# A change to a kernel

A Trainium2 kernel in raw Bass. Each change is traced through the code before it is run; then its result is given, and at the end why.

## The inputs

From the reference program:

~~~python
D_MODEL = 1024
BATCH = 1
SEQ = 256
DEPTH = 2
CHUNK = 64
N_A_LAYERS = DEPTH // 2
N_B_LAYERS = DEPTH - N_A_LAYERS
GMLP_BLOCK = 128
GMLP_WIDTH = D_MODEL
GMLP_GROUPS = 8
GMLP_GROUP_DIM = GMLP_WIDTH // GMLP_GROUPS
N_HEADS = 16
HEAD_DIM = D_MODEL // N_HEADS
LEFT_CHUNKS = 8
BAND = (LEFT_CHUNKS + 1) * CHUNK
PAD = LEFT_CHUNKS * CHUNK
REL_CLIP = 128
REL_SIZE = 2 * REL_CLIP + 1
D_FF = ((8 * D_MODEL // 3 + 127) // 128) * 128
CONV_WIDTH = 3
EPS = 1e-6
NEG_INF = -1e30
HEAD_DIM_2 = 64
N_HEADS_2 = D_MODEL // HEAD_DIM_2
FOX_HEADS = N_HEADS_2 // 2
SWA_HEADS = N_HEADS_2 - FOX_HEADS
SWA_KV_HEADS = max(1, SWA_HEADS // 4)
SWA_WINDOW = 128
Q_BLOCK = 128
DSA_HEADS = N_HEADS_2
DSA_KV_HEADS = max(1, DSA_HEADS // 4)
IDX_HEADS = 8
IDX_DIM = 64
DSA_TOPK_MAX = 256
D_FF_2 = 2816
N_EXPERTS = 8
TOP_K = 2
D_FF_EXPERT = 1408
ROPE_THETA = 10000.0
NORM_EPS = 1e-6
N_EVEN = (DEPTH + 1) // 2
N_ODD = DEPTH // 2
EVEN_IN = sum(EVEN_SPLITS)
ODD_IN = sum(ODD_SPLITS)
def setup_inputs(seed=0):
    out = dict(first_inputs(seed))
    for name, value in second_inputs(seed + 1).items():
        if name != "x":
            out[name + "_2"] = value
    return out
def setup_inputs(seed=0):
    import zlib
    import numpy as np
    out = dict(_drawn_inputs(seed))
    spreads = {}
    factors = {'a_v_norm_g': 3.639,
     'a_b_s': 3.695,
     'kv_norm_g': 4.077,
     'b_norm_g': 8.0,
     'f_conv_b': 3.828,
     'e_norm_mix_2': 3.711,
     'e_sinks_2': 6.449,
     'o_norm_mix_2': 3.004,
     'o_router_b_2': 20.397,
     'o_norm_ffn_2': 3.457}
    for name, (base, spread) in spreads.items():
        noise = np.random.default_rng([zlib.crc32(name.encode()), seed]).standard_normal(out[name].shape)
        drawn = base * np.exp(spread * noise) if base else spread * noise
        out[name] = __import__('jax').numpy.asarray(drawn.astype(out[name].dtype))
    for name, factor in factors.items():
        out[name] = (out[name] * factor).astype(out[name].dtype)
    return out
~~~

## The kernel

This version passes the check below. Parts that the changes do not touch are left out, as marked.

~~~python
from contextlib import ExitStack
import concourse.bass as bass
from concourse import mybir
F32 = mybir.dt.float32
F32R = mybir.dt.float32r
I32 = mybir.dt.int32
U32 = mybir.dt.uint32
ALU = mybir.AluOpType
ACT = mybir.ActivationFunctionType
AXX = mybir.AxisListType.X
P = 128
D = 1024
S = 256
NT = S // P
KT = D // P
DH = 64
NH = D // DH
FF = 2816
FK = FF // P
# ... lines 20 to 28 left out
EXP = 18
# ... lines 30 to 32 left out
E_IN = 2312
O_IN = 2120
E_ORDER = (3, 4, 0, 1, 2)
G_ORDER = (2, 3, 0, 1)
O_ORDER = (3, 4, 0, 1, 2)
TOPK = S // 4
# ... lines 39 to 52 left out
C_GA, C_GKV, C_GB, C_GF0, C_GF1, C_GEM, C_GEF, C_GOM, C_GOF = (KT * n for n in range(9))
C_CW = 9 * KT
C_CB = C_CW + 2 * 3 * 2 * FK
C_BS = C_CB + 2 * 2 * FK
C_AB = C_BS + KT
C_END = C_AB + 2 * 6 * KT
# ... lines 59 to 62 left out
def slots_of(kt, w):
    if kt * w <= SLOT:
        return [kt]
    return ([kt % 4] if kt % 4 else []) + [4] * (kt // 4)
ADA = 24
FIRST = [2, 2, 4]
class Plan:
    def __init__(self):
        self.width, self.kind, self.q, self.at, self.qat, self.ada = [], [], [], {}, {}, []
        self.nq = 0
        def add(widths, behind=()):
            for i, w in enumerate(widths):
                self.kind.append("w")
                self.width.append(w)
                self.q.append(self.nq)
                self.nq += 1
                if i in behind:
                    self.kind.append("a")
                    self.width.append(SLOT)
                    self.q.append(None)
                    self.ada.append((len(self.kind) - 1, *divmod(len(self.ada), ADA)))
        def begin(name):
            self.at[name], self.qat[name] = len(self.kind), self.nq
        def proj(name, n, order=None, kt=KT, behind=(), first=None):
            begin(name)
            parts = [slots_of(kt, w) for _, w in chunks_of(n, order)]
            if first:
                parts[0] = first
            add([k * w for (_, w), ks in zip(chunks_of(n, order), parts) for k in ks], behind)
# ... lines 92 to 112 stand in the diff
        for _ in range(NE):
            expert()
        begin("more")
        expert()
        begin("end")
        self.s_of = [s for s, q in enumerate(self.q) if q is not None]
class Tally:
    def __init__(self):
        self.n, self.per, self.i = {}, {}, None
    def up(self, name, k=1):
        self.n[name] = self.n.get(name, 0) + k
        return self(name)
    def __call__(self, name, less=0):
        v = self.n.get(name, 0) - less
        return v if self.i is None or not self.per.get(name) else self.i * self.per[name] + v
    def loop(self, i, **per):
        self.i, self.per, self.start = i, per, dict(self.n)
    def end(self, turns):
        for k in set(self.n) | set(self.per):
            made = self.n.get(k, 0) - self.start.get(k, 0)
            assert made == self.per.get(k, 0), (k, made)
            self.n[k] = self.n.get(k, 0) + made * (turns - 1)
        self.i = None
def build_program(nc, x_in, cols_in, rows_in, c_in, vg_in, fg1_in, fg_in, pos_in, ws_in, toep_in, rw_in, stream_in, out):
    PL = Plan()
    AT, QAT = PL.at, PL.qat
    ctx = ExitStack()
    with ctx:
        def sb(name, shape, dt=F32):
            return ctx.enter_context(nc.sbuf_tensor(name, shape, dt))
        sems = {}
        def sem(name):
            if name not in sems:
                sems[name] = ctx.enter_context(nc.semaphore(name))
# ... lines 147 to 154 stand in the diff
            pass
        raw = sb("raw", [P, RAW, SLOT])
        whi = sb("whi", [P, SPL, SLOT], F32R)
        gates = sb("gates", [P, 2, D])
        ident = sb("ident", [P, P])
        ones = sb("ones", [P, P])
        tri = sb("tri", [P, P])
        causal = sb("causal", [P, S])
        window = sb("window", [P, S])
        cols = sb("cols", [P, C_END])
        rows = sb("rows", [P, R_END])
        rw = sb("rw", [P, KT, NE])
# ... lines 167 to 172 stand in the diff
        posi = sb("posi", [P, NT], I32)
        ps = ctx.enter_context(nc.psum_tensor("ps", [P, 8, 512], F32))
        comb = sb("comb", [P, NT, NE])
        member = sb("member", [P, NT, NE])
        place = sb("place", [P, NT, 2 * NE])
        count = sb("count", [1, NE + 1], I32)
        iotai = sb("iotai", [P, P], I32)
        iota = sb("iota", [P, P])
        mx8 = sb("mx8", [P, NT, 8])
        ix8 = sb("ix8", [P, NT, 8], U32)
        idxf = sb("idxf", [P, NT, 8])
        g2 = sb("g2", [P, NT, 4])
# ... lines 185 to 194 stand in the diff
        xT_c = tok[:, 2 * NT * D:3 * NT * D].rearrange("p (k s) -> p k s", k=KT)
        ab = tok[:, 2048:3072].rearrange("p (t c) -> p t c", t=NT)
        conv = tok[:, 3072:4096].rearrange("p (f s) -> p f s", f=4)
        sg = tok[:, 4096:4608].rearrange("p (f s) -> p f s", f=2)
        bias = af[:, 0:NH * S].rearrange("p (h k) -> p h k", h=NH)
        two_of = lambda x: x.rearrange("p (e k) -> p e k", e=2)
        sm_0, sm_1 = two_of(af[:, 4096:4864]), two_of(af[:, 4864:5632])
        SM_C, PT_C = (sm_0, sm_1, two_of(lf[:, 4096:4864])), (two_of(tok[:, 1024:1792]), two_of(tok[:, 2048:2816]))
        SM_E, PT_E = (sm_0, sm_1, two_of(af[:, 1280:2048])), (two_of(tok[:, 5376:6144]), two_of(tok[:, E_W:E_W + 768]))
        SM_O, PT_O = (sm_0, sm_1, two_of(tok[:, 0:768])), (two_of(tok[:, 5376:6144]), two_of(tok[:, O_IN:O_IN + 768]))
        qT = lf[:, 0:2048].rearrange("p (k s) -> p k s", k=KT)
        kT = lf[:, 2048:4096].rearrange("p (k s) -> p k s", k=KT)
        fqT = lf[0:DF, 0:2048].rearrange("p (h s) -> p h s", h=8)
        fkT = lf[0:DF, 2048:4096].rearrange("p (h s) -> p h s", h=8)
        sqT = lf[:, 4096:5120].rearrange("p (k s) -> p k s", k=4)
        skT = lf[:, 5120:5632].rearrange("p (k s) -> p k s", k=2)
        iqT = lf[:, 4096:5120].rearrange("p (k s) -> p k s", k=4)
        ikT = lf[:, 5120:5376]
        rot = af[:, 0:4 * NT * DH // 2].rearrange("p (n f) -> p n f", n=4)
        ws = lf[:, 0:1024].rearrange("p (g j) -> p g j", g=KT)
        wsT = lf[:, 1024:2048].rearrange("p (g i) -> p g i", g=KT)
        vg = lf[:, 2048:3072]
        xT_b = lf[:, 0:2048].rearrange("p (k s) -> p k s", k=KT)
        kd = af[:, 0:1024].rearrange("p (t j c d) -> p t j c d", t=NT, j=4, c=2)
        ikd = af[:, 1024:1280].rearrange("p (t c d) -> p t c d", t=NT, c=2)
        rt = [af[:, 1280 + n * 640:1280 + (n + 1) * 640] for n in range(4)]
        lgf = af[:, 3840:3920].rearrange("p (n t h) -> p n t h", n=5, t=NT)
        rt_o = (tok[:, NT * O_IN:NT * O_IN + 1152], af[:, 1280:2432])
        score = af[:, 2432:2944].rearrange("p (t k) -> p t k", t=NT)
        left = af[:, 2944:3456].rearrange("p (t k) -> p t k", t=NT)
        relu = af[:, 3456:4480].rearrange("p (b k) -> p b k", b=4)
        gt = af[:, 3968:4480].rearrange("p (t k) -> p t k", t=NT)
        eq = af[:, 4480:4992].rearrange("p (t k) -> p t k", t=NT)
        dsab = score
        rws = af[:, 0:KT * NE].rearrange("p (k e) -> p k e", k=KT)
        rt_add = st[:, 48:48 + NE]
        macc = TB
        xg = tok[:, 0:KT * P].rearrange("p (k s) -> p k s", k=KT)
        xt = tok[:, 4608:5632]
        thi = alo[:, FE // P:FE // P + 8, :].rearrange("p (t k) s -> p t (k s)", t=NT)
        tlo = ahi[:, FE // P + 1:FE // P + 9, :].rearrange("p (t k) s -> p t (k s)", t=NT)
        sgx = tok[:, 4096:4352]
        abx = tok[:, KT * P:KT * P + W].rearrange("p (b c) -> p b c", b=2)
        G = ahi[:, FE // P + 9, :].rearrange("p (t j) -> p t j", t=NT)
        GT = ahi[:, FE // P, :].rearrange("p (t i) -> p t i", t=NT)
        yhi, ylo = xhi[:, :, P:S], xlo[:, :, P:S]
        yg = tok[:, 4608:5632]
        rt_logit = st[:, 32:48].rearrange("p (t e) -> p t e", t=NT)
        def pair(n, w=W):
            return ps[:, 2 * n:2 * n + 2, 0:w]
        def trb(b):
            return ps[:, 6 + b, :].rearrange("p (k s) -> p k s", k=2)
        block = ctx.enter_context(nc.Block())
        def head(q, k, v, mask, h):
            return dict(q=q, k=k, v=v, mask=mask, h=h)
        half = lambda x, hh, k: x[hh % 2 * DH:(hh % 2 + 1) * DH, k]
        CHUNKED = [head(half(qT, hh, hh // 2), half(kT, hh, hh // 2), TC[:, :, hh * DH:(hh + 1) * DH],
                        lambda t, hh=hh: bias[:, hh, S - (t + 1) * P:S], hh) for hh in range(NH)]
        EVEN = ([head(half(sqT, hh, hh // 2), half(skT, hh, hh // 4), te[:, :, E_SV + hh // 4 * DH:E_SV + (hh // 4 + 1) * DH],
                      lambda t: window[:, S - (t + 1) * P:S], hh) for hh in range(8)]
                + [head(fqT[:, hh], fkT[:, hh], te[:, :, E_FV + hh * DH:E_FV + (hh + 1) * DH],
                        lambda t: causal[:, S - (t + 1) * P:S], 8 + hh) for hh in range(8)])
        ODD = [head(half(qT, hh, hh // 2), half(kT, hh, hh // 4), to[:, :, 1280 + hh // 4 * DH:1280 + (hh // 4 + 1) * DH],
                    lambda t: dsab[:, t, 0:(t + 1) * P], hh) for hh in range(NH)]
# ... lines 259 to 265 stand in the diff
            eng.wait_ge(sem("lo_done"), PL.s_of[q] + 1 if i is None else i * per + (PL.s_of[q] + 1))
        @block.sync
        def _(sp):
            for t in range(NT):
                sp.dma_start(h[:, t, :], x_in[0, t * P:(t + 1) * P, :]).then_inc(sem(f"x_landed{t}"), 16)
            def load(s, i=None, src=None):
                if s >= RAW:
                    if PL.kind[s - RAW] == "a":
                        sp.wait_ge(sem("lo_done"), s - RAW + 1)
                    else:
                        done = PL.q[s - RAW] + 1
                        sp.wait_ge(sem("w_used"), done if i is None else i * EXP + done)
                w = PL.width[s]
                src = s if src is None else src
                at = stream_in[src, :, 0:w] if i is None else stream_in[bass.ds(i * EXP + src, 1), :, 0:w].rearrange("o p n -> p (o n)")
                sp.dma_start(raw[:, s % RAW, 0:w], at).then_inc(sem(f"landed{s % RAW}"), 16)
            for s in range(AT["moe"]):
                load(s)
                if s == 2:
# ... lines 285 to 292 stand in the diff
                for j in range(EXP):
                    load(AT["moe"] + j, i)
            sp.wait_ge(sem("counted"), 1)
            most = sp.value_load(count[0:1, NE:NE + 1])
            with sp.If(most > P):
                with sp.Fori(0, NE) as i:
                    n = sp.value_load(count[0:1, bass.ds(i, 1)])
                    with sp.If(n > P):
                        for j in range(EXP):
                            load(AT["more"] + j, i, src=AT["moe"] + j)
                    with sp.Else():
                        step = 16 * (EXP // RAW)
                        for s in range(AT["more"], AT["more"] + RAW):
                            sp.wait_ge(sem(f"landed{s % RAW}"), i * step + 16 * (s // RAW))
                            sp.sem_inc(sem(f"landed{s % RAW}"), step)
            for n in range(2):
                for t, done in enumerate(("out_first", "out_second")):
                    c = slice(n * W, (n + 1) * W)
                    sp.wait_ge(sem(done), n + 1)
                    sp.dma_start(out[0, t * P:(t + 1) * P, c], TA[:, t, c]).then_inc(sem("stored"), 16)
            sp.wait_ge(sem("stored"), 2 * 16 * NT)
        @block.gpsimd
        def _(g):
# ... lines 316 to 325 left out
            g.affine_select(out=causal[:, P:S], in_=causal[:, P:S], compare_op=ALU.is_ge, fill=NEG, base=0,
                            pattern=[[-1, P]], channel_multiplier=1).then_inc(sem("consts"), 1)
            g.affine_select(out=window[:, P:S], in_=window[:, P:S], compare_op=ALU.is_ge, fill=NEG, base=0,
# ... lines 329 to 335 left out
            g.memset(bias[0:DH, :, P + DH:S], NEG).then_inc(sem("bias_ready"), 1)
            g.wait_ge(sem("h_added"), 7 * NT)
            g.dma_start(gates[:, 0, :], fg_in.to_broadcast([P, D])).then_inc(sem("fg_landed"), 16)
        @block.tensor
        def _(pe):
# ... lines 341 to 348 left out
            def product(width, kt, xh, xl, at_slot=None, early=False, mid=None, after=None, parts=None):
# ... lines 350 to 354 left out
                parts = parts or slots_of(kt, width)
                for j, n in enumerate(parts):
# ... lines 357 to 363 left out
                    for t in range(NT):
                        for k in range(n):
                            kk = k0 + k
                            last = mm3(ps[:, 2 * pr_ + t, 0:width], xh[:, kk, t * P:(t + 1) * P], xl[:, kk, t * P:(t + 1) * P],
                                       wh[:, k, :], wl[:, k, :], kk == 0, kk == kt - 1)
                        if early and j == len(parts) - 1 and t == 0:
# ... lines 370 to 377 left out
            def proj(width, early=False, mid=None, after=None):
                def second_half(j, k):
                    if k > 4 and late_x[0]:
                        pe.wait_ge(sem("x_ready"), T.up("x_ready", 2))
                        late_x[0] = False
                product(width, KT, xhi, xlo, at_slot=second_half, early=early, mid=mid, after=after)
            def down(kt, late, after=None):
# ... lines 385 to 391 left out
                product(W, kt, ahi, alo, at_slot=hidden_ready)
                product(W, kt, ahi, alo, early=True, after=after)
# ... lines 394 to 422 left out
            def normed_product(src, after=None):
                pr_ = chunk_n[0] % 2
                chunk_n[0] += 1
                def idle(n):
                    for _ in range(n):
                        pe.matmul(ps[:, 2 * pr_, 0:S], tri[:, :], causal[:, :], start=True, stop=True)
# ... lines 429 to 474 left out
            def transposes(n, i=None):
                pe.wait_ge(sem("tok_ready"), T.up("tok_ready"))
                pe.wait_ge(sem("tr_free"), T("tr"))
                for f in range(n):
                    for t in range(NT):
                        last = pe.transpose(ps[:, 6 + f // 2, (f % 2) * S + t * P:(f % 2) * S + (t + 1) * P],
# ... lines 481 to 498 left out
                return mid
            def gated_ffn(n_tr, mid=None, after=None, normed=False):
                n = FK // 2
                if normed:
                    normed_product(TA, gate_blocks(0, 1, 0))
                    proj(W, after=gate_blocks(0, 1, 1))
                    transposes(n_tr)
                else:
                    x_ready()
                for j in range(2 if normed else 0, n):
                    proj(W, mid=None if j else mid)
                    if j:
                        transposes(n_tr)
                down(FK, lambda: transposes(n_tr), after)
            def gate_blocks(layer, g, hf, at=1):
# ... lines 514 to 521 stand in the diff
                            c = 4 * hf + k
                            m = pe.transpose(ps[:, 5, k * P:(k + 1) * P], gcol[:, layer, g, c:c + 1].to_broadcast([P, P]), ident[:, :])
                        m.then_inc(sem("gates_psum"), 1)
                return after
            def scores(units, p):
                b, sc = T.n.get("att", 0), chunk_n[0] % 2
                if p >= 2:
                    pe.wait_ge(sem("att_m"), 2 * (b + p - 1))
                for t in range(NT):
                    for e in range(2):
                        a = units[2 * p + e]
                        m = pe.matmul(ps[:, (4 if p % 2 else 2 * sc) + e, parts(t)], a["q"][:, t * P:(t + 1) * P],
                                      a["k"][:, 0:(t + 1) * P], start=True, stop=True)
                m.then_inc(sem("att_s"), 1)
            def first_scores(units):
# ... lines 537 to 539 left out
            def attention(units, sm, pT, after=None, mid=None, between=lambda: None):
# ... lines 541 to 553 left out
                def values(p):
# ... lines 555 to 560 left out
                    for kk in range(NT):
                        for e in range(2):
                            o = ps[e * DH:(e + 1) * DH, 2 * (1 - sc) + g % 2, p % 2 * S + kk * P:(p % 2 + 1) * S]
                            m = pe.matmul(o, units[2 * p + e]["v"][:, kk, :], pT[p % 2][:, e, kk * S:kk * P + S],
# ... lines 565 to 583 left out
                product(W, KT, xhi, xlo, early=True, after=after, mid=mid)
# ... lines 585 to 602 left out
            def spatial(j):
                if j == 0:
# ... lines 605 to 607 left out
                    for g in range(KT):
                        pe.matmul(ps[:, (0, 1, 4, 5)[g // 2], (g % 2) * S:(g % 2 + 1) * S].rearrange("p (t c) -> p t c", t=NT),
                                  wsT[:, g, :], TB[:, :, g * P:(g + 1) * P], start=True, stop=True).then_inc(sem("spatial"), 1)
            def gated(r, at):
                def mid(j):
                    if j == at:
# ... lines 614 to 620 left out
            proj(W, early=True, after=lead(2))
# ... lines 622 to 647 left out
            width = [w for _, w in chunks_of(E_IN, E_ORDER)]
# ... lines 649 to 721 left out
            def route_shift(j):
                lead(2)(j)
                if j == 0:
                    pe.wait_ge(sem("rw_landed"), 16)
                    for k in range(KT):
                        m = pe.matmul(ps[:, 4, NE:2 * NE], shf2[:, 1, 1, k:k + 1].to_broadcast([P, P]), rw[:, k, :],
# ... lines 728 to 737 left out
            def keep_on(n):
                for _ in range(n):
                    pe.matmul(ps[:, 2 * (chunk_n[0] % 2), 0:S], tri[:, :], causal[:, :], start=True, stop=True)
# ... lines 741 to 816 left out
            def out_of(i, first=False, turn_next=False):
                if not first:
                    pe.wait_ge(sem("y_added"), T("x_y"))
                for j in range(6):
# ... lines 821 to 828 left out
                    for k in range(2 * j, min(2 * j + 2, FE // P)):
                        for n in range(2):
                            a = (k - 2 * j) * D + n * W
                            m = mm3(ps[:, 3 + n, :], ahi[:, k, 0:P], alo[:, k, 0:P], whi[:, s % SPL, a:a + W],
# ... lines 833 to 885 left out
        def _(act):
            T = Tally()
            act.dma_start(posi[:, :], pos_in).then_inc(sem("rows_landed"), 16)
            act.dma_start(rows[:, :], rows_in.to_broadcast([P, R_END])).then_inc(sem("rows_landed"), 16)
            act.dma_start(cols[:, :], cols_in).then_inc(sem("cols_landed"), 16)
# ... lines 891 to 953 left out
            def residual(kt=KT):
                for _ in range(2):
                    used[0] += len(slots_of(kt, W))
# ... lines 957 to 959 left out
            def residual_then(gain, kt=KT):
                used[0] += len(slots_of(kt, W))
                split(used[0] + AHEAD)
                next_pair()
                used[0] += len(slots_of(kt, W))
# ... lines 965 to 974 left out
            def residual_normed(kt, layer, part, gained=False):
                slots = len(slots_of(kt, W))
# ... lines 977 to 981 left out
                split(used[0] + (1 if kt > KT else 2))
                next_pair()
                def square(t, hf):
                    c = slice(hf * W, (hf + 1) * W)
                    act.activation(TA[:, t, c], h[:, t, c], ACT.Square, accum_out=st[:, 8 * hf + t:8 * hf + t + 1]).then_inc(sem("sq"), 1)
                    if gained:
                        act.wait_ge(sem("hg"), T.up("hg"))
                        junk = gates[:, 1, 0:W] if t and hf else TC[:, t, c]
# ... lines 990 to 995 left out
                for t in range(NT):
# ... lines 997 to 1004 left out
                    for k in range(4, KT):
                        m = act.activation(xT_c[:, k, t * P:(t + 1) * P], ps[:, 7, (k - 4) * P:(k - 3) * P], ACT.Identity,
                                           scale=scl2[:, layer, part, k:k + 1], bias=shf2[:, layer, part, k:k + 1])
                    m.then_inc(sem("tr_free"), 1)
            def conv_ffn(layer):
                n = FK // 2
                cw = C_CW + layer * 3 * 2 * FK
                cb = C_CB + layer * 2 * FK
                def evac(first=False):
                    chunk()
                    if not first:
                        act.wait_ge(sem("tr"), T("tr", -1))
                    by_tile(ab, next_pair(), ACT.Copy).then_inc(sem("tok_ready"), 1)
                def convolve(j, between=lambda: None):
                    act.wait_ge(sem("tr"), T.up("tr"))
                    act.wait_ge(sem("conv_used"), T("conv_used"))
                    for f in range(4):
                        c = (f % 2) + (f // 2) * FK + 2 * j
                        sc, bi = cols[:, cw + 4 * FK + c:cw + 4 * FK + c + 1], cols[:, cb + c:cb + c + 1]
                        m = act.activation(conv[:, f, :], ps[:, 6 + f // 2, (f % 2) * S:(f % 2 + 1) * S], ACT.Identity,
                                           scale=sc, bias=bi)
                    m.then_inc(sem("conv_a"), 1)
                    between()
# ... lines 1028 to 1036 stand in the diff
                    convolve(j, (lambda: split(used[0] + LEAD)) if j == n - 2 else lambda: None)
                split(used[0] + LEAD + 1)
                convolve(n - 1, lambda: split(used[0] + LEAD + 2))
            def evac_gated(m):
                chunk()
                if T.n.get("sg_used", 0):
                    act.wait_ge(sem("sg_used"), T("sg_used"))
                act.activation(sg[:, :, 0:m], next_pair(2 * m)[:, :, m:2 * m], ACT.Silu).then_inc(sem("silu"), 1)
                T.up("sg_used")
            def gated_ffn():
                n = FK // 2
                for j in range(n):
                    evac_gated(256)
                    if j < 2:
                        take_gate(1, j)
# ... lines 1052 to 1096 left out
            for r in range(2):
                tail(xT_c, cols[:, C_GA:C_GA + KT], rounds=(r,))
                split(r + 1)
            tail(xT_c, cols[:, C_GA:C_GA + KT], rounds=(2,))
            split(3)
            tail(xT_c, cols[:, C_GA:C_GA + KT], rounds=(3,))
            stats(h, False)
            act.wait_ge(sem("rinv"), T.up("rinv", NT))
            for n in range(4):
                dst = (TB if n < 2 else TA)[:, :, (n % 2) * W:(n % 2 + 1) * W]
                if n == 3:
                    split(used[0] + 2 + AHEAD)
                    tail(xT_c, rounds=(0, 1))
                take_scaled(dst, ACT.Gelu_apprx_tanh, 2 if n else len(FIRST))
                T.up("acc")
# ... lines 1112 to 1117 stand in the diff
                        act.activation(table[:, :, :].rearrange("p t f -> p (t f)"), rot[:, k, :], ACT.Sin).then_inc(sem("tables"), 1)
                    act.wait_ge(sem("acc_free"), 2)
                    stats(TB, False)
            tail(xT_c, rounds=(2, 3))
            residual_then(cols[:, C_GF0:C_GF0 + KT])
            conv_ffn(0)
            residual_then(cols[:, C_GKV:C_GKV + KT], FK)
            take_scaled(TB[:, :, 0:W])
            tail(xT_b, cols[:, C_GB:C_GB + KT], rounds=(0, 1))
            take_scaled(TB[:, :, W:D])
            tail(xT_b, cols[:, C_GB:C_GB + KT], rounds=(2, 3))
            keys = lambda r: copies([kT[:, 2 * r:2 * r + 2, :]], first=r)
            queries = lambda r: copies([qT[:, 2 * r:2 * r + 2, :]], scale=DH ** -0.5, first=r)
            take_scaled(TC[:, :, 0:W])
# ... lines 1132 to 1146 left out
            residual_then(cols[:, C_GF1:C_GF1 + KT])
            conv_ffn(1)
            def take_gate(g, hf):
                act.wait_ge(sem("gates_psum"), T.up("gates_psum"))
                act.activation(gates[:, g, hf * W:(hf + 1) * W], ps[:, 5, :], ACT.Copy).then_inc(sem("gates_ready"), 1)
            residual_normed(FK, 0, 0, gained=True)
# ... lines 1153 to 1181 left out
            residual_normed(FK, 1, 0)
# ... lines 1183 to 1253 left out
            def take_gathered(between=lambda: None):
                for b in range(2):
# ... lines 1256 to 1258 left out
                    for k in range(4):
                        kk = 4 * b + k
                        m = act.activation(xg[:, kk, :], ps[:, 5 + 2 * b, k * P:(k + 1) * P], ACT.Identity,
                                           scale=scl2[:, 1, 1, kk:kk + 1], bias=shf2[:, 1, 1, kk:kk + 1])
                    m.then_inc(sem("xg"), 1)
            def silu(j, i):
# ... lines 1265 to 1269 left out
                act.activation(sgx[:, 0:m], ps[:, (2, 0, 1)[j % 3], m:2 * m], ACT.Silu).then_inc(sem("x_silu"), 1)
                T.up("x_sg")
            def places():
                act.wait_ge(sem("gt_psum"), T.up("x_gt"))
                act.activation(GT, ps[:, 2, 0:S].rearrange("p (t i) -> p t i", t=NT), ACT.Copy).then_inc(sem("gt_copied"), 1)
            def hi_of(j):
                f = 2 if j < 5 else 1
                act.wait_ge(sem("x_tr"), T.up("x_tr"))
                act.activation(ahi[:, 2 * j:2 * j + f, 0:P], ps[:, 6, 0:f * P].rearrange("p (f s) -> p f s", f=f), ACT.Copy)\
# ... lines 1279 to 1294 left out
            def expert(i, first=False, last=False):
                act.activation(st[:, 30:31], ones[:, 0:1], ACT.Silu)
# ... lines 1297 to 1319 left out
            assert pos[0] == used[0] == QAT["more"]
# ... lines 1321 to 1357 left out
        def _(dve):
# ... lines 1359 to 1365 left out
            seen = [0]
# ... lines 1367 to 1371 left out
                    w = PL.width[s]
                    dve.wait_ge(sem("hi_done"), q + 1 if i is None else i * per + (q + 1))
                    dve.tensor_tensor(low(q)[:, 0:w], raw[:, s % RAW, 0:w], whi[:, q % SPL, 0:w].bitcast(F32),
                                      ALU.subtract).then_inc(sem("lo_done"), 1)
                    if s + 1 < len(PL.kind) and PL.kind[s + 1] == "a":
                        modulate(s + 1)
            def modulate(s):
                at, layer, n = PL.ada[seen[0]]
                assert at == s
                if seen[0] == 0:
                    dve.wait_ge(sem("cs"), 1)
                seen[0] += 1
                dve.wait_ge(sem(f"landed{s % RAW}"), 16 * (s // RAW + 1))
                for b in range(2):
                    blk = 2 * n + b
# ... lines 1387 to 1402 stand in the diff
                split(used[0] + AHEAD)
                if wait:
                    dve.wait_ge(sem("w_used"), used[0])
            def moments():
                for t in range(NT):
                    dve.wait_ge(sem("sq"), T.up("sq"))
                    dve.tensor_scalar(st[:, 2 + t:3 + t], st[:, t:t + 1], 1.0 / D, EPS, ALU.mult, ALU.add).then_inc(sem("ms"), 1)
            def inverses():
                for t in range(NT):
                    dve.wait_ge(sem("rms"), T.up("rms"))
                    dve.reciprocal(st[:, 6 + t:7 + t], st[:, 4 + t:5 + t]).then_inc(sem("rinv"), 1)
            def normalise(src, dst, gain=None, name="xn"):
                moments()
                for t in range(NT):
                    dve.wait_ge(sem("rms"), T.up("rms"))
# ... lines 1418 to 1440 left out
            def add_h(pr_, n, t, gate=None):
# ... lines 1442 to 1445 left out
                link(dve.tensor_tensor(tmp, ps[:, 2 * pr_ + t, :], gates[:, gate, n * W:(n + 1) * W], ALU.mult))
                return dve.tensor_tensor(hs, tmp, hs, ALU.add)
            def residual(gate=None, kt=KT, lead=False):
                slots = len(slots_of(kt, W))
# ... lines 1450 to 1468 left out
            def residual_normed(kt, gate, layer, part, gained=False):
                slots = len(slots_of(kt, W))
                def gain(t, n):
                    c = slice(n * W, (n + 1) * W)
                    dve.tensor_tensor(TB[:, t, c], h[:, t, c], gates[:, 0, c], ALU.mult).then_inc(sem("hg"), 1)
# ... lines 1474 to 1501 left out
                def halves(t, hf):
                    x = xT_c[:, 4 * hf:4 * hf + 4, t * P:(t + 1) * P]
                    hi, lo = (y[:, 4 * hf:4 * hf + 4, t * P:(t + 1) * P] for y in (xhi, xlo))
                    link(dve.tensor_copy(hi, x))
                    dve.tensor_tensor(lo, x, hi.bitcast(F32), ALU.subtract).then_inc(sem("x_ready"), 1)
                def first_blocks(t):
                    dve.wait_ge(sem("tr_first"), T.up("tr_first"))
                    for k in range(4):
                        m = dve.tensor_scalar(xT_c[:, k, t * P:(t + 1) * P], ps[:, 6, k * P:(k + 1) * P], scl2[:, layer, part, k:k + 1],
                                              shf2[:, layer, part, k:k + 1], ALU.mult, ALU.add)
                    link(m)
                    halves(t, 0)
                def last_blocks(t):
                    dve.wait_ge(sem("tr_free"), T.up("tr"))
                    halves(t, 1)
                chunk(slots=slots)
                pr_ = next_pair()
                if gained:
                    dve.wait_ge(sem("fg1_landed"), 16)
                for t in range(NT):
                    m = add_h(pr_, 0, t, gate)
                m.then_inc(sem("h_half"), 1)
                dve.wait_ge(sem("h_half"), T.up("h_half"))
                dve.sem_inc(sem("acc_free"), 1)
                if gained:
                    for t in range(NT):
# ... lines 1528 to 1533 stand in the diff
                    e = st[:, 2 + t:3 + t] if gained else st[:, 28 + t:29 + t]
                    m = dve.tensor_scalar(e, st[:, t:t + 1], 1.0 / D, EPS, ALU.mult, ALU.add)
                    if gained:
                        m = dve.tensor_scalar(st[:, 14 + t:15 + t], st[:, 10 + t:11 + t], 1.0 / D, None, ALU.mult)
                link(m)
                dve.wait_ge(sem("t0_done"), T.up("t0_done"))
                add(pr_, 0)
                factor(0)
                normed(0)
                first_blocks(0)
                dve.wait_ge(sem("w_used"), used[0])
                add(pr_, 1)
                T.up("acc", 2)
                dve.wait_ge(sem("h_added"), T("h_added"))
# ... lines 1548 to 1553 left out
            def residual_then(kt=KT):
                residual(kt=kt, lead=True)
# ... lines 1556 to 1559 left out
            def conv_ffn(layer):
                n = FK // 2
                cw = C_CW + layer * 3 * 2 * FK
                def convolve(j, between=lambda: None):
                    dve.wait_ge(sem("conv_a"), T.up("conv_a"))
                    for tap, d in ((1, 1), (0, 2)):
                        for f in range(4):
                            c = cw + tap * 2 * FK + (f % 2) + (f // 2) * FK + 2 * j
                            o = conv[:, f, d:S]
                            src = ps[:, 6 + f // 2, (f % 2) * S:(f % 2 + 1) * S - d]
                            m = dve.scalar_tensor_tensor(o, src, cols[:, c:c + 1], o, ALU.mult, ALU.add)
# ... lines 1571 to 1581 left out
                    hi, lo = ahi[:, 2 * j:2 * j + 2, :], alo[:, 2 * j:2 * j + 2, :]
# ... lines 1583 to 1599 left out
            def turn_in(j, f):
                dve.wait_ge(sem("tr"), T.up("tr"))
                src = trb(0)[:, 0:f, :]
                hi, lo = ahi[:, 2 * j:2 * j + f, :], alo[:, 2 * j:2 * j + f, :]
# ... lines 1604 to 1618 left out
            def gated_ffn(gate):
                n = FK // 2
# ... lines 1621 to 1626 left out
            def attention(units, sm, pT):
# ... lines 1628 to 1640 left out
                def weigh(p):
# ... lines 1642 to 1646 left out
                    for t in range(NT):
                        x = sm[p % 3][:, :, parts(t)]
                        m = dve.tensor_tensor(x, x, w[:, t, :].unsqueeze(2).to_broadcast([P, 2, (t + 1) * P]), ALU.mult)
# ... lines 1650 to 1674 left out
            def rope(v, heads, t, rt=rt):
                x1, x2 = v[:, :, 0:DH // 2], v[:, :, DH // 2:DH]
                w = heads * DH // 2
                cb = cosT[:, t, :].unsqueeze(1).to_broadcast([P, heads, DH // 2])
                sb_ = sinT[:, t, :].unsqueeze(1).to_broadcast([P, heads, DH // 2])
# ... lines 1680 to 1729 left out
            def gate_tokens(groups):
                for g in groups:
                    dve.wait_ge(sem("spatial"), g // 2 * 2 + 2)
                    u = TA[:, :, g * P:(g + 1) * P]
                    s_ = ps[:, (0, 1, 4, 5)[g // 2], (g % 2) * S:(g % 2 + 1) * S].rearrange("p (t c) -> p t c", t=NT)
                    dve.scalar_tensor_tensor(u, s_, cols[:, C_BS + g:C_BS + g + 1], u, ALU.add, ALU.mult).then_inc(sem("gz_ready"), 1)
# ... lines 1736 to 1745 left out
            residual_then(FK)
# ... lines 1747 to 1764 left out
            residual_normed(FK, None, 0, 0, gained=True)
# ... lines 1766 to 1771 left out
            fb = rows[:, R_FB:R_FB + 8].unsqueeze(1).to_broadcast([P, NT, 8])
# ... lines 1773 to 1801 left out
            residual_normed(FK, 1, 1, 0)
# ... lines 1803 to 1807 left out
            def rotate(first, heads):
                x = to[:, :, first:first + heads * DH].rearrange("p t (g d) -> p t g d", d=DH // 2)
                xc, xs = (r[:, 0:NT * heads * DH].rearrange("p (t g d) -> p t g d", t=NT, d=DH // 2) for r in rt_o)
                table = lambda c: c[:, :, :].unsqueeze(2).to_broadcast([P, NT, 2 * heads, DH // 2])
                part = lambda y, e: y.rearrange("p t (h e) d -> p t h e d", e=2)[:, :, :, e, :]
                dve.tensor_tensor(xc, x, table(cosT), ALU.mult)
                link(dve.tensor_tensor(xs, x, table(sinT), ALU.mult))
                dve.tensor_tensor(part(x, 0), part(xc, 0), part(xs, 1), ALU.subtract)
                link(dve.tensor_tensor(part(x, 1), part(xc, 1), part(xs, 0), ALU.add))
# ... lines 1817 to 1852 left out
            both(lambda t, nk: dve.tensor_tensor(score[:, t, 0:nk], score[:, t, 0:nk], causal[:, S - nk:S], ALU.add))
# ... lines 1854 to 1881 left out
            both(lambda t, nk: dve.scalar_tensor_tensor(dsab[:, t, 0:nk], gt[:, t, 0:nk], -NEG, causal[:, S - nk:S],
# ... lines 1883 to 1885 left out
            scl_of = scl2[:, 1, 1, :].unsqueeze(2).to_broadcast([P, KT, NE])
# ... lines 1887 to 1929 left out
            of = lambda c: idxf[:, :, c:c + 1].to_broadcast([P, NT, NE])
            each = experts[:, :].unsqueeze(1).to_broadcast([P, NT, NE])
# ... lines 1932 to 1950 left out
            dve.tensor_tensor(cb, cb, g2[:, :, 2:3].to_broadcast([P, NT, NE]), ALU.mult)
            link(dve.tensor_tensor(eqe[:, :, :], eqe[:, :, :], g2[:, :, 3:4].to_broadcast([P, NT, NE]), ALU.mult))
# ... lines 1953 to 1959 left out
            assert used[0] == QAT["moe"] and seen[0] == 2 * ADA
# ... lines 1961 to 1983 left out
            def lo_of(j):
                f = 2 if j < 5 else 1
                dve.wait_ge(sem("x_hi"), T.up("x_hi"))
                dve.tensor_tensor(alo[:, 2 * j:2 * j + f, 0:P], ps[:, 6, 0:f * P].rearrange("p (f s) -> p f s", f=f),
                                  ahi[:, 2 * j:2 * j + f, 0:P].bitcast(F32), ALU.subtract).then_inc(sem("x_a"), 1)
# ... lines 1989 to 1994 left out
            def gate_output(i):
                dve.wait_ge(sem("w_used"), i * EXP + used[0])
                for n in range(2):
                    c = slice(n * W, (n + 1) * W)
                    dve.tensor_tensor(yg[:, c], ps[:, 3 + n, :], gates[:, 1, c], ALU.mult).then_inc(sem("yg"), 1)
# ... lines 2000 to 2020 left out
            def sum_into_h(t):
                link(dve.tensor_tensor(macc[:, t, :], macc[:, t, :], gates[:, 1, :], ALU.mult))
# ... lines 2023 to 2065 left out
            assert pos[0] == used[0] == QAT["more"]
# ... lines 2067 to 2103 left out
            dve.tensor_tensor(macc[:, 0, :], h[:, 0, :], gates[:, 0, :], ALU.mult).then_inc(sem("end_gain"), 1)
# ... lines 2105 to 2110 left out
            for n in range(2):
                c = slice(n * W, (n + 1) * W)
                dve.scalar_tensor_tensor(TA[:, 1, c], h[:, 1, c], st[:, 7:8], gates[:, 0, c], ALU.mult, ALU.mult)\
                    .then_inc(sem("out_second"), 1)
_OUT = ((1, S, D), "float32")
def stream_of(a):
    import numpy as np
    pl = Plan()
    out = np.zeros((pl.at["more"], P, SLOT), np.float32)
# ... lines 2120 to 2124 left out
    def proj(w, order=None, first=None):
        kt = w.shape[0] // P
        blocks = w.reshape(kt, P, -1)
        for i, (c, n) in enumerate(chunks_of(w.shape[1], order)):
            k0 = 0
            for m in first if first and i == 0 else slots_of(kt, n):
                put(blocks[k0:k0 + m, :, c:c + n])
                k0 += m
# ... lines 2133 to 2136 left out
    proj(side_by_side(a["f_w_in"][0][:, :FF], a["f_w_in"][0][:, FF:]))
# ... lines 2138 to 2141 left out
    proj(side_by_side(a["f_w_in"][1][:, :FF], a["f_w_in"][1][:, FF:]))
    proj(a["f_w_down"][1])
    proj(a["e_w_in_2"][0], E_ORDER)
# ... lines 2145 to 2149 left out
    assert place[0] == pl.qat["moe"]
# ... lines 2151 to 2158 left out
    for s, layer, n in pl.ada:
        w = a["e_ada_w_2" if layer == 0 else "o_ada_w_2"][0].reshape(D, -1, P)
        out[s] = w[:, 2 * n:2 * n + 2, :].transpose(2, 1, 0).reshape(P, SLOT)
    return out
def kernel(**inputs):
    import numpy as np
    import concourse.bacc as bacc
# ... lines 2166 to 2168 left out
        v = v.reshape(-1, P)
        return v.T
    cols = np.concatenate([by_feature(v) for v in (
        a["a_norm_g"], a["kv_norm_g"], a["b_norm_g"], a["f_norm_g"][0], a["f_norm_g"][1],
        a["e_norm_mix_2"], a["e_norm_ffn_2"], a["o_norm_mix_2"], a["o_norm_ffn_2"],
        a["f_conv_w"], a["f_conv_b"], a["a_b_s"], a["e_ada_b_2"], a["o_ada_b_2"])], axis=1)
    assert cols.shape == (P, C_END)
    half = DH // 2
    inv_freq = (ROPE_THETA ** (-np.arange(half, dtype=np.float32) / np.float32(half))).astype(np.float32)
    rows = np.concatenate([a["e_forget_b_2"].ravel(), a["e_sinks_2"].ravel(), a["o_router_b_2"].ravel(), inv_freq])[None]
    rel = np.clip(P + np.arange(P)[:, None] - np.arange(S)[None, :], -REL, REL) + REL
    arrays = {
        "x": a["x"], "cols": cols, "rows": rows, "c": a["c_2"].reshape(1, D), "vg": a["a_v_norm_g"], "fg1": a["final_norm_g"][None], "fg": a["final_norm_2"][None],
        "positions": by_feature(a["positions_2"]), "w_s": a["a_w_s"], "toep": a["b_rel_bias"][0][:, rel].transpose(1, 0, 2), "router": a["o_router_w_2"][0],
# ... lines 2183 to 2189 stand in the diff
    return run(nc, [{f"{n}_dram": v for n, v in arrays.items()}], core_ids=[0]).results[0]["y"]
~~~

## The check

Each version is built for the chip and then run in the instruction-level simulator with its race detector on. The run must end, and the outputs must be finite and agree with the reference within bounds. A version can fail by a data race, a semaphore race, a deadlock, NaN or inf, wrong values, a read of memory that it has not written, or a refusal by the build. The simulator fills memory that was never written with NaN and refuses most reads of bytes that still belong to an earlier tile. The race detector takes semaphore waits and drains, with what follows from them, as order. Queue order serves between TensorE's matmuls and transposes, except in the row-tile case below; on another engine it does not order a compute instruction's write after an earlier compute instruction's read, whatever the distance. It also counts as data races, when nothing orders them, two engines on one PSUM bank and 32-partition quadrant, reads included; two matmuls from different row tiles of one tiling mode into one bank and quadrant; and two Pool instructions in which different Q7 cores both read or both write the same 16 partitions, the cores being counted from each operand's start partition. A wait on an engine's compute instruction covers its earlier compute instructions. Most reads of SBUF or PSUM bytes last written under another tensor's name are refused, padding included.

## Change 1, to the kernel above

~~~diff
--- before.py
+++ after.py
@@ -92,21 +92,21 @@
         def expert():
             add([SLOT] * 10 + [SLOT // 2] * 2 + [SLOT] * 5 + [SLOT // 2])
         odd = range(1, 22, 2)
-        early = (0, 1, 2, 3, 4, 6, 7, 8)
         proj("gmlp_in", 2 * D, G_ORDER, first=FIRST)
-        proj("gmlp_out", D)
-        proj("up0", 2 * FF, behind=odd[1:])
-        proj("down0", D, kt=FK, behind=early)
-        proj("kv", 2 * D, behind=range(8))
-        proj("q", D, behind=range(3))
-        proj("attn_out", D)
-        proj("up1", 2 * FF, behind=odd)
-        proj("down1", D, kt=FK, behind=early)
+        proj("gmlp_out", D, behind=(0, 1))
+        proj("up0", 2 * FF)
+        proj("down0", D, kt=FK, behind=(1, 2, 3, 4, 6, 7, 8, 9))
+        proj("kv", 2 * D, behind=(2, 3, 5, 7))
+        proj("q", D, behind=(1,))
+        proj("attn_out", D, behind=(0, 1))
+        proj("up1", 2 * FF)
+        proj("down1", D, kt=FK, behind=(1, 2, 3, 4, 6, 7, 8))
+        assert len(self.ada) == ADA
+        proj("e_in", E_IN, E_ORDER, behind=(3, 5, 7))
+        proj("e_out", D, behind=(0, 1))
+        proj("e_up", 2 * FF, behind=odd)
+        proj("e_down", D, kt=FK, behind=(1, 2, 4, 5, 6, 7, 8, 9))
         assert len(self.ada) == 2 * ADA
-        proj("e_in", E_IN, E_ORDER)
-        proj("e_out", D)
-        proj("e_up", 2 * FF)
-        proj("e_down", D, kt=FK)
         proj("o_in", O_IN, O_ORDER)
         proj("o_out", D)
         begin("moe")
@@ -147,8 +147,11 @@
             return sems[name]
         def low(q):
             return wlo[:, PL.s_of[q] % RAW, :]
+        with nc.sbuf_tensor("ahi", [P, FK, S], F32R) as ahi, nc.sbuf_tensor("alo", [P, FK, S], F32R) as alo:
+            pass
+        af = sb("attn_scratch", [P, FK * S])[:, :]
+        lf = sb("head_scratch", [P, FK * S])[:, :]
         h = sb("h", [P, NT, D])
-        tok = sb("tok", [P, 3 * NT * D])
         xhi = sb("xhi", [P, KT, S], F32R)
         xlo = sb("xlo", [P, KT, S], F32R)
         with nc.sbuf_tensor("wlo", [P, RAW, SLOT], F32R) as wlo:
@@ -167,6 +170,7 @@
         scl2 = sb("scl", [P, 2, 2, KT])
         shf2 = sb("shf", [P, 2, 2, KT])
         gcol = sb("gcol", [P, 2, 2, KT])
+        c_row = sb("c_row", [P, D])
         st = sb("st", [P, 64])
         cosT = sb("cosT", [P, NT, DH // 2])
         sinT = sb("sinT", [P, NT, DH // 2])
@@ -185,10 +189,7 @@
         sx = sb("sx", [P, 2, 4, NT, 4])
         eqe = sb("eqe", [P, NT, NE])
         experts = sb("experts", [P, NE])
-        with nc.sbuf_tensor("ahi", [P, FK, S], F32R) as ahi, nc.sbuf_tensor("alo", [P, FK, S], F32R) as alo:
-            pass
-        af = sb("attn_scratch", [P, FK * S])[:, :]
-        lf = sb("head_scratch", [P, FK * S])[:, :]
+        tok = sb("tok", [P, 3 * NT * D])
         TA, TB, TC = (tok[:, n * NT * D:(n + 1) * NT * D].rearrange("p (t d) -> p t d", t=NT) for n in range(3))
         te = tok[:, 0:NT * E_W].rearrange("p (t d) -> p t d", t=NT)
         to = tok[:, 0:NT * O_IN].rearrange("p (t d) -> p t d", t=NT)
@@ -259,7 +260,6 @@
         for units, bufs in ((CHUNKED, SM_C), (EVEN, SM_E), (ODD, SM_O)):
             for u, a in enumerate(units):
                 a["sm"] = bufs[u // 2 % 3][:, u % 2, :]
-        c_row = gates[:, 1, :]
         neg_max, total, sink, weight = ((lambda u, t, c=c: sx[:, u // 4 % 2, c, t, u % 4:u % 4 + 1]) for c in range(4))
         parts = lambda t: slice(t * P, t * P + (t + 1) * P)
         def wait_lo(eng, q, i=None, per=0):
@@ -285,8 +285,8 @@
                     sp.dma_start(ws, ws_in.rearrange("o g i j -> i (o g) j")).then_inc(sem("ws_landed"), 16)
                 if s == 3:
                     sp.dma_start(vg, vg_in.to_broadcast([P, D])).then_inc(sem("vg_landed"), 16)
-                if s == 8:
-                    sp.dma_start(c_row, c_in.to_broadcast([P, D])).then_inc(sem("c_landed"), 16)
+                if s == 5:
+                    sp.dma_start(c_row[:, :], c_in.to_broadcast([P, D])).then_inc(sem("c_landed"), 16)
                 if s == 12:
                     sp.dma_start(gates[:, 0, :], fg1_in.to_broadcast([P, D])).then_inc(sem("fg1_landed"), 16)
             with sp.Fori(0, NE) as i:
@@ -514,8 +514,7 @@
                 def after(j):
                     if j == at:
                         n = T.up("gates") - 1
-                        if n == 0:
-                            pe.wait_ge(sem("modulated"), 1)
+                        pe.wait_ge(sem("modulated"), layer + 1)
                         if n:
                             pe.wait_ge(sem("gates_ready"), n)
                         for k in range(4):
@@ -1028,9 +1027,6 @@
                     act.wait_ge(sem("conv_b"), T.up("conv_b"))
                     act.activation(sg, conv[:, 2:4, :], ACT.Silu).then_inc(sem("silu"), 1)
                     T.up("conv_used")
-                if layer == 0:
-                    act.wait_ge(sem("c_landed"), 16)
-                    act.activation(c_row, c_row, ACT.Silu).then_inc(sem("cs"), 1)
                 evac(first=True)
                 for j in range(n - 1):
                     evac()
@@ -1112,6 +1108,8 @@
                 if n == 0:
                     act.wait_ge(sem("wsT_psum"), 1)
                     act.activation(wsT.rearrange("p (b g) i -> p b (g i)", b=2), ps[:, 4:6, :], ACT.Copy).then_inc(sem("wsT_ready"), 1)
+                    act.wait_ge(sem("c_landed"), 16)
+                    act.activation(c_row[:, :], c_row[:, :], ACT.Silu).then_inc(sem("cs"), 1)
                 if n == 1:
                     act.wait_ge(sem("angle"), 1)
                     for table, k in ((sinT, 1), (cosT, 3)):
@@ -1387,16 +1385,15 @@
                     part, kind, k = blk // (3 * KT), blk // KT % 3, blk % KT
                     wk = raw[:, s % RAW, b * D:(b + 1) * D]
                     at = C_AB + layer * 6 * KT + blk
-                    m = dve.tensor_tensor_reduce(wk, wk, c_row, 1.0, cols[:, at:at + 1], ALU.mult, ALU.add,
+                    m = dve.tensor_tensor_reduce(wk, wk, c_row[:, :], 1.0, cols[:, at:at + 1], ALU.mult, ALU.add,
                                                  (shf2, scl2, gcol)[kind][:, layer, part, k:k + 1])
                 m.then_inc(sem("lo_done"), 1)
-                if seen[0] == 2 * ADA:
+                if seen[0] % ADA == 0:
                     dve.wait_ge(sem("lo_done"), s + 1)
                     for part in range(2):
-                        at = (C_GEM, C_GEF)[part]
-                        x = scl2[:, :, part, :]
-                        g = cols[:, at:at + 4 * KT].rearrange("p (l r) -> p l r", l=2)[:, :, 0:KT]
-                        m = dve.scalar_tensor_tensor(x, x, 1.0, g, ALU.add, ALU.mult)
+                        at = (C_GEM, C_GEF, C_GOM, C_GOF)[2 * layer + part]
+                        x = scl2[:, layer, part, :]
+                        m = dve.scalar_tensor_tensor(x, x, 1.0, cols[:, at:at + KT], ALU.add, ALU.mult)
                     m.then_inc(sem("modulated"), 1)
             def chunk(wait=True, slots=2):
                 used[0] += slots
@@ -1528,6 +1525,7 @@
                         gain(t, 0)
                 used[0] += slots
                 split(used[0] + 2)
+                dve.wait_ge(sem("modulated"), layer + 1)
                 pr_ = next_pair()
                 dve.wait_ge(sem("sq"), T.up("sq", 4 if gained else 2))
                 for t in range(NT):
@@ -2183,7 +2181,7 @@
         "stream": stream_of(a),
     }
     arrays = {k: np.ascontiguousarray(v) for k, v in arrays.items()}
-    nc = bacc.Bacc("TRN2", target_bir_lowering=False, num_devices=1)
+    nc = bacc.Bacc("TRN2", target_bir_lowering=False, num_devices=1, dynamic_dma_scratch_size=8192)
     args = [nc.dram_tensor(f"{n}_dram", v.shape, mybir.dt.from_np(v.dtype), kind="ExternalInput").ap() for n, v in arrays.items()]
     args.append(nc.dram_tensor("y", _OUT[0], F32, kind="ExternalOutput").ap())
     build_program(nc, *args)
~~~

### Trace

1. Hunks in order.
 - Plan: new `behind` sets, plus an `assert len(self.ada) == ADA` after `down1`. This moves the "a" slots in the `raw` ring.
 - Allocation: `ahi`/`alo` with `af`/`lf` move to the front, `tok` to the end; `c_row` becomes its own [P, D] tensor.
 - The alias `c_row = gates[:, 1, :]` goes.
 - SP: the c load moves from s == 8 to s == 5.
 - PE: `gate_blocks` waits `modulated >= layer + 1` on every call.
 - ACT: Silu of `c_row` moves from `conv_ffn(0)` to the n == 0 turn of gmlp_in.
 - DVE: the `scl2` finish runs once per layer; `residual_normed` gains a `modulated` wait.
 - Builder: `dynamic_dma_scratch_size=8192`.

2. Do the counts and indices fit? An "a" slot carries two blocks of 6*KT = 48, so 24 per layer. SLOT is 2*8*128 = 2048, from the reshape in `stream_of`. gmlp_out has 4 widths and gets 2. down0 has 12 (6 per chunk) and gets 8. kv has 8 and gets 4, q gets 1, attn_out 2, and down1, highest index 8, gets 7. The sum is 24, so the first assert holds. e_in has five chunks; the 264 chunk needs 2112 > 2048, so it also has two slots, 10 widths, and gets 3 at most at index 7. e_out gets 2, e_up 11 of 22 widths, e_down 8 up to index 9. That is 24 more, 48 in all. All are placed before `begin("moe")`, as the old 48 were (10+8+8+3+11+8), so AT["moe"], and with it the expert loops' landed and `lo_done` bases, is unchanged.

3. Do layer and column selection hold? `divmod(len(self.ada), ADA)` gives (0, 23) for the 24th and (1, 23) for the 48th. At seen = 24 the local `layer` is 0, so the columns are C_GEM, C_GEF; at seen = 48 they are C_GOM, C_GOF. The old view took C_GEM + l*2*KT, which is the same mapping. The bias index is untouched. `x = scl2[:, layer, part, :]` is [P, 8] against `cols[:, at:at + KT]`, also [P, 8]. Before it stands `dve.wait_ge(sem("lo_done"), s + 1)`; every slot increments `lo_done` once, on DVE, so the reductions of all 24 slots have finished. No +1 is applied twice to layer 0.

4. Space: `c_row` adds 4096 bytes per partition, while the scratch falls from the usual 16 KiB to 8192, a net drop of 4096. The total cannot be formed (SPL and others are omitted), but it shrinks. `ahi`, `alo` and `af`, `lf` are each 22*256*4 = 22528 bytes and are still allocated and freed in the same pattern, so the overlay stays exact. Smaller scratch concerns SWDGE rings only; the printed Pool DMA is one broadcast into `gates[:, 0, :]` with 128 rows. The Trainium skill's page on debugging hangs names too many descriptors for the carveout as a cause; 128 row copies are far from such a count. Other Pool DMAs are left out.

5. Who writes `c_row` before it is read? SP issues the c load after load(5), `c_landed` reaches 16, and ACT waits 16 before the in-place Silu, which raises `cs`. DVE waits `cs` 1 at seen == 0. The Silu operands are SBUF fp32, legal for ACT. The buffer is no longer under ACT's `junk = gates[:, 1, 0:W]` or `take_gate(1, ...)`, which matters because modulation now runs on until e_down. Nothing printed writes the new `c_row` later.

6. Does the first modulation, now much earlier, read landed `cols`? It reads `cols[:, at:at + 1]` during gmlp_in, before `gate_tokens`. ACT uses `cols[:, C_GA:...]` in `tail` before the Silu, so its wait on `cols_landed` precedes `cs`, and the wait on `cs` carries that order to DVE. The omitted lines hold ACT's own wait, but the old tail needs it.

7. Can DVE wait for `cs` while ACT needs DVE? gmlp_in has 3+2+2+2 = 9 weights, so the first "a" follows q 9, slot 10. At the first chunk used is 3 and the split reaches 3 + AHEAD, which stays below q 9 for any AHEAD up to 6. AHEAD's value is omitted. ACT's n == 0 turn needs only chunk 0, `wsT_psum`, `rinv` and the c load, none of which lies behind q 9. The SP load(5) precedes the c DMA and needs at most slots early in chunk 0.

8. Is `modulated` reached by the new DVE wait? In `residual_normed` for down1, `chunk(slots=6)` adds 6, then `used[0] += slots` gives base + 12, and `split(used[0] + 2)` covers all of down1, index 8 included. Modulated 1 is issued there or earlier, ahead of the wait on the same queue. For e_down the last "a" follows index 9, again under 14; layer 1 waits 2 and gets it. Call (0,1) waits a value already reached.

9. ACT also reads `scl2` and `shf2` as scale and bias in `residual_normed`. Its input is PE's transposes of TA, whose data comes from DVE's `normed`, issued after the `modulated` wait. A wait on that chain covers the finish. In `first_blocks` DVE reads after its own wait, so the same-engine read-after-write, which the Trainium skill's VectorE page says DRAIN does not protect, is closed by `dve.wait_ge(sem("modulated"), layer + 1)`.

10. PE: `gate_blocks(0, ...)` belongs to the e layer, after down1, with modulated at 1. Layer 1 gates need 2, issued in e_down. If a hidden call ran layer 1 inside e_down's second product, DVE's split of index 9 would still stand before its own wait for that product's result. `gates_ready` counts are unchanged. Each `gcol` read is now covered by its own layer's finish.

11. Can the ring jam? EXP // RAW in the landed step suggests RAW divides 18; take 6. Load s waits for the weight in slot s-6. Around gmlp_out the slots run 9 w, 10 a, 11 w, 12 a, 13 w, 14 w. If AHEAD is 3, ACT at n == 3 splits up to q 11, slot 13, needing slot 7 (q 7), which the current chunk uses; previously it needed slot 5. So ACT may wait on PE in mid chunk there, before `tail(xT_c, rounds=(0, 1))`. A jam would need PE's `mid` to wait for that tail before using q 7. The lines of `gated` and `product` that would settle this are left out.

12. Elsewhere in that ring: e_out is w a w a w w, six slots, so its four weights still fit at once. down0 begins w w a, looser than the old w a w a; kv is looser than before. e_up copies the old up1 density. e_down is w w a w a w w a, no denser than the old down0. No printed wait closes a cycle.

13. Weighing: counts, columns, waits and data lifetimes close. The riskiest new access is DVE's early read of `c_row` and `cols`, closed by `dve.wait_ge(sem("cs"), 1)`. The remaining doubt is a deadlock from shifted "a" slots meeting hidden lookahead, around gmlp_out or the attention of the e layer; nothing printed establishes it. The forecast is a pass.

Verdict before the run: it passes the check (chance of passing: 74 in 100).

### Result

The version passed the check. It also gave the right result on a Trainium2 chip.

## Why change 1 passed

A near version deadlocked:

~~~text
DeadlockException: Deadlock detected!
simulate(): machine quiescent with 48 timeline(s) still parked — deadlock:
  core 0 I-10664: parked on SemWait { wait: SyncWait { sync_type: semaphore, id: 146, ant_name: Some("modulated"), wait_mode: sem_ge_imm, wait_value: Some(1), wait_reg: None }, receive_overhead_ns: 11 }
  core 0 I-297: parked on SemWait { wait: SyncWait { sync_type: semaphore, id: 111, ant_name: Some("w_used"), wait_mode: sem_ge_imm, wait_value: Some(94), wait_reg: None }, receive_overhead_ns: 0 }
[cut]
~~~

From that version to this one:

~~~diff
--- before.py
+++ after.py
@@ -1514,5 +1514,4 @@
                 chunk(slots=slots)
                 pr_ = next_pair()
-                dve.wait_ge(sem("modulated"), layer + 1)
                 if gained:
                     dve.wait_ge(sem("fg1_landed"), 16)
@@ -1527,4 +1526,5 @@
                 used[0] += slots
                 split(used[0] + 2)
+                dve.wait_ge(sem("modulated"), layer + 1)
                 pr_ = next_pair()
                 dve.wait_ge(sem("sq"), T.up("sq", 4 if gained else 2))
~~~

The fragile place is where DVE in `residual_normed` waits for the layer's modulation. For `down1`, `dve.wait_ge(sem("modulated"), layer + 1)` is met only by DVE itself, once `split` has passed the last "a" slot, behind index 8. The weights before `down1` number 9 + 4 + 22 + 12 + 8 + 4 + 4 + 22 = 85, so index 8 is q 93.

In the passing version `used[0]` goes to 91 and then 97. `split(used[0] + 2)` covers all of `down1`, and only then comes the wait.

The near version waited before that split, with only `chunk(slots=slots)` and its `split(used[0] + AHEAD)` done. AHEAD is not printed; the deadlock fits a reach from 91 that stops short of q 93. DVE then waited for an increment later in its own stream.

The message shows `modulated` wanting 1 and `w_used` wanting 94. 94 is q 93 + 1, the weight before that "a" slot, and it is likely SP's ring load waiting for a weight whose low part DVE never made. The messages do not name engines, so pairing I-10664 with the DVE wait is likely, not shown.

The rule comes from the code: an in-order queue cannot pass a wait whose increment it issues later.

The trace in hindsight. Step 8 decided it: it put "`used[0] += slots` gives base + 12, and `split(used[0] + 2)` covers all of down1" before the wait, which is exactly the order the near version lacks.

The counts recheck: 24 "a" slots per layer, nine gmlp_in weights, first "a" at slot 10, 22528 bytes for each scratch.

Steps 7 and 11 leaned on AHEAD, RAW and omitted lines; step 11 took RAW as 6 by guess. The pass settles its open ring doubt around gmlp_out, and step 4's space doubt for the build. Step 13 named the `c_row` read as riskiest, though the near run shows the `modulated` wait was the narrower place.

To carry over. When work in a lookahead stream is moved and a wait for its result is added on the same engine, compute how far that engine's splits have reached at the wait, and check that the last increment lies before it in that engine's own order.
